# Fifth buffer group for the key pages of the sample attention, with a table-driven schedule of key units

A Trainium2 kernel in raw Bass, reviewed for correctness before it was run.

## The reference

~~~python
import functools
import jax, jax.numpy as jnp
from jax import lax
import numpy as np
D_MODEL = 2048
BATCH = 1
SEQ = 256
DEPTH = 1
DEC_BATCH = 8
DEC_SEQ = 4
PAST_LEN = 2048
PAGE_SIZE = 128
N_META = 16
ATTN_WIDTH = D_MODEL // 2
N_HEADS = 8
HEAD_DIM = ATTN_WIDTH // N_HEADS
N_KV_HEADS = 4
ROT_DIM = HEAD_DIM // 4
N_IDX_HEADS = 8
IDX_DIM = 64
IDX_ROT_DIM = IDX_DIM // 4
TOPK_MAX = 256
POOL_WIDTH = D_MODEL - ATTN_WIDTH
POOL_WINDOWS = (2, 4, 8, 16)
POOL_GROUP = POOL_WIDTH // len(POOL_WINDOWS)
POOL_CTX = max(POOL_WINDOWS) - 1
MIX_WIDTH = ATTN_WIDTH + POOL_WIDTH
D_FF = 5632
CONV_WIDTH = 3
ROPE_THETA = 500000.0
Q_BLOCK = 128
LN_EPS = 1e-5
DEEPNORM_ALPHA = (2.0 * DEPTH) ** 0.25
DEEPNORM_BETA = (8.0 * DEPTH) ** -0.25
IN_SIZES = (N_HEADS * HEAD_DIM, N_KV_HEADS * HEAD_DIM, N_KV_HEADS * HEAD_DIM,
            N_IDX_HEADS * IDX_DIM, IDX_DIM, N_IDX_HEADS, POOL_WIDTH)
IN_WIDTH = sum(IN_SIZES)
IN_OFFSETS = tuple(int(o) for o in np.cumsum(IN_SIZES)[:-1])
kernel_name = "hymba_dsa_pool_convffn_deepnorm_step"
def layer_norm(x, g, b):
    xf = x.astype(jnp.float32)
    mu = jnp.mean(xf, axis=-1, keepdims=True)
    var = jnp.mean(jnp.square(xf - mu), axis=-1, keepdims=True)
    y = (xf - mu) * lax.rsqrt(var + LN_EPS) * g.astype(jnp.float32) + b.astype(jnp.float32)
    return y.astype(x.dtype)
def rope_partial(x, pos, rot_dim):
    half = rot_dim // 2
    inv_freq = ROPE_THETA ** (-jnp.arange(half, dtype=jnp.float32) / half)
    ang = pos.astype(jnp.float32)[:, None] * inv_freq[None, :]
    cos = jnp.cos(ang)[:, None, :]
    sin = jnp.sin(ang)[:, None, :]
    xr = x[..., :rot_dim].astype(jnp.float32)
    x1, x2 = xr[..., :half], xr[..., half:]
    rot = jnp.concatenate([x1 * cos - x2 * sin, x2 * cos + x1 * sin], axis=-1).astype(x.dtype)
    return jnp.concatenate([rot, x[..., rot_dim:]], axis=-1)
def split_proj(x, w_in):
    h = jnp.einsum('btd,de->bte', x, w_in)
    B, T, _ = h.shape
    q, k, v, iq, ik, iw, p = jnp.split(h, IN_OFFSETS, axis=-1)
    return (q.reshape(B, T, N_HEADS, HEAD_DIM), k.reshape(B, T, N_KV_HEADS, HEAD_DIM),
            v.reshape(B, T, N_KV_HEADS, HEAD_DIM), iq.reshape(B, T, N_IDX_HEADS, IDX_DIM),
            ik, iw, p)
def index_scores(iq, iw, ik):
    s = jnp.einsum('bqhd,bsd->bqhs', iq, ik).astype(jnp.float32) * (IDX_DIM ** -0.5)
    w = iw.astype(jnp.float32) * (N_IDX_HEADS ** -0.5)
    return jnp.einsum('bqhs,bqh->bqs', jax.nn.relu(s), w)
def gather_rows(rows, idx):
    return jax.vmap(lambda r, i: r[i])(rows, idx)
def sparse_attend(q, k_sel, v_sel, valid):
    B, Q, H, Dh = q.shape
    kvh = k_sel.shape[3]
    qg = q.reshape(B, Q, kvh, H // kvh, Dh)
    s = jnp.einsum('bqgrd,bqkgd->bqgrk', qg, k_sel).astype(jnp.float32) * (Dh ** -0.5)
    s = jnp.where(valid[:, :, None, None, :], s, -jnp.inf)
    p = jax.nn.softmax(s, axis=-1).astype(v_sel.dtype)
    o = jnp.einsum('bqgrk,bqkgd->bqgrd', p, v_sel)
    return o.reshape(B, Q, H * Dh)
def prompt_attention(q, k, v, iq, ik, iw, topk):
    B, T = q.shape[:2]
    nb = -(-T // Q_BLOCK)
    pad = nb * Q_BLOCK - T
    key_pos = jnp.arange(T)
    def to_blocks(a):
        a = jnp.pad(a, [(0, 0), (0, pad)] + [(0, 0)] * (a.ndim - 2))
        return a.reshape((B, nb, Q_BLOCK) + a.shape[2:]).swapaxes(0, 1)
    def one_block(args):
        qb, iqb, iwb, pb = args
        score = index_scores(iqb, iwb, ik)
        score = jnp.where(key_pos[None, None, :] <= pb[None, :, None], score, -jnp.inf)
        _, idx = lax.top_k(score, topk)
        valid = idx <= pb[None, :, None]
        return sparse_attend(qb, gather_rows(k, idx), gather_rows(v, idx), valid)
    blocks_pos = jnp.arange(nb * Q_BLOCK).reshape(nb, Q_BLOCK)
    out = lax.map(one_block, (to_blocks(q), to_blocks(iq), to_blocks(iw), blocks_pos))
    return out.swapaxes(0, 1).reshape(B, nb * Q_BLOCK, -1)[:, :T]
def sample_attention(q, k, v, iq, ik, iw, pos, cache_k, cache_v, cache_idx_k, page_table, topk):
    DB, Q = q.shape[:2]
    past_ik = cache_idx_k[page_table].reshape(DB, PAST_LEN, IDX_DIM)
    ik_all = jnp.concatenate([past_ik, ik.astype(past_ik.dtype)], axis=1)
    key_pos = jnp.arange(PAST_LEN + Q)
    score = index_scores(iq, iw, ik_all)
    score = jnp.where(key_pos[None, None, :] <= pos[None, :, None], score, -jnp.inf)
    _, idx = lax.top_k(score, topk)
    valid = idx <= pos[None, :, None]
    in_past = idx < PAST_LEN
    ip = jnp.minimum(idx, PAST_LEN - 1)
    phys = jax.vmap(lambda pt, pg: pt[pg])(page_table, ip // PAGE_SIZE)
    off = ip % PAGE_SIZE
    inew = jnp.clip(idx - PAST_LEN, 0, Q - 1)
    sel = in_past[..., None, None]
    k_sel = jnp.where(sel, cache_k[phys, off], gather_rows(k, inew).astype(cache_k.dtype))
    v_sel = jnp.where(sel, cache_v[phys, off], gather_rows(v, inew).astype(cache_v.dtype))
    return sparse_attend(q.astype(k_sel.dtype), k_sel, v_sel, valid)
def multiscale_pool(p_ext, pos):
    Q = pos.shape[0]
    n_ctx = p_ext.shape[1] - Q
    B, _, C = p_ext.shape
    cs = jnp.concatenate([jnp.zeros((B, 1, C), jnp.float32),
                          jnp.cumsum(p_ext.astype(jnp.float32), axis=1)], axis=1)
    hi = cs[:, n_ctx + 1:]
    x_self = p_ext[:, n_ctx:].astype(jnp.float32)
    outs = []
    for g, w in enumerate(POOL_WINDOWS):
        c0, c1 = g * POOL_GROUP, (g + 1) * POOL_GROUP
        lo = cs[:, n_ctx + 1 - w: n_ctx + 1 - w + Q, c0:c1]
        cnt = jnp.minimum(w, pos + 1).astype(jnp.float32)[None, :, None]
        outs.append((hi[:, :, c0:c1] - lo) / cnt - x_self[:, :, c0:c1])
    return jnp.concatenate(outs, axis=-1).astype(p_ext.dtype)
def conv_ffn(x, u_prefix, w_up, conv_w, conv_b, w_down):
    u = jnp.einsum('btd,de->bte', x, w_up)
    u_ext = jnp.concatenate([u_prefix.astype(u.dtype), u], axis=1)
    Q = u.shape[1]
    c = conv_b
    for j in range(CONV_WIDTH):
        c = c + conv_w[j] * u_ext[:, j:j + Q]
    gate, val = jnp.split(c, 2, axis=-1)
    h = jax.nn.silu(gate) * val
    return jnp.einsum('btf,fd->btd', h, w_down), u_ext[:, -(CONV_WIDTH - 1):]
def trunk_layer(x, pos, pool_prefix, conv_prefix, attend, w_in, w_pool, pool_scale, w_out,
                ln1_g, ln1_b, w_up, conv_w, conv_b, w_down, ln2_g, ln2_b):
    q, k, v, iq, ik, iw, p = split_proj(x, w_in)
    q = rope_partial(q, pos, ROT_DIM)
    k = rope_partial(k, pos, ROT_DIM)
    iq = rope_partial(iq, pos, IDX_ROT_DIM)
    ik = rope_partial(ik[:, :, None, :], pos, IDX_ROT_DIM)[:, :, 0]
    a = attend(q, k, v, iq, ik, iw).astype(x.dtype)
    p_ext = jnp.concatenate([pool_prefix.astype(p.dtype), p], axis=1)
    pooled = multiscale_pool(p_ext, pos)
    B, Q, _ = pooled.shape
    m = jnp.einsum('bqgc,gce->bqge', pooled.reshape(B, Q, len(POOL_WINDOWS), POOL_GROUP),
                   w_pool).reshape(B, Q, POOL_WIDTH) * pool_scale
    mix = jnp.einsum('bqm,md->bqd', jnp.concatenate([a, m], axis=-1), w_out)
    x = layer_norm(DEEPNORM_ALPHA * x + mix, ln1_g, ln1_b)
    f, conv_state = conv_ffn(x, conv_prefix, w_up, conv_w, conv_b, w_down)
    x = layer_norm(DEEPNORM_ALPHA * x + f, ln2_g, ln2_b)
    return x, k, v, ik, p_ext[:, -POOL_CTX:], conv_state
def setup_inputs(seed: int = 0) -> dict:
    key = jax.random.key(seed)
    ks = jax.random.split(key, 24)
    n_pages = PAST_LEN // PAGE_SIZE
    n_used = DEC_BATCH * n_pages
    n_phys = n_used + max(1, n_used // 4)
    nrm = jax.random.normal
    f32 = jnp.float32
    page_table = jax.random.permutation(ks[0], n_phys)[:n_used].reshape(DEC_BATCH, n_pages).astype(jnp.int32)
    return {
        "x_prompt": nrm(ks[1], (BATCH, SEQ, D_MODEL), f32),
        "x_sample": nrm(ks[2], (DEC_BATCH, DEC_SEQ, D_MODEL), f32),
        "cache_k": nrm(ks[3], (DEPTH, n_phys, PAGE_SIZE, N_KV_HEADS, HEAD_DIM), f32),
        "cache_v": nrm(ks[4], (DEPTH, n_phys, PAGE_SIZE, N_KV_HEADS, HEAD_DIM), f32),
        "cache_idx_k": nrm(ks[5], (DEPTH, n_phys, PAGE_SIZE, IDX_DIM), f32),
        "state_pool": nrm(ks[6], (DEPTH, DEC_BATCH, POOL_CTX, POOL_WIDTH), f32),
        "state_conv": nrm(ks[7], (DEPTH, DEC_BATCH, CONV_WIDTH - 1, 2 * D_FF), f32),
        "page_table": page_table,
        "meta_tokens": nrm(ks[8], (N_META, D_MODEL), f32),
        "w_in": nrm(ks[9], (DEPTH, D_MODEL, IN_WIDTH), f32) * D_MODEL ** -0.5,
        "w_pool": nrm(ks[10], (DEPTH, len(POOL_WINDOWS), POOL_GROUP, POOL_GROUP), f32) * POOL_GROUP ** -0.5,
        "pool_scale": 1.0 + 0.02 * nrm(ks[11], (DEPTH, POOL_WIDTH), f32),
        "w_out": nrm(ks[12], (DEPTH, MIX_WIDTH, D_MODEL), f32) * (MIX_WIDTH ** -0.5) * DEEPNORM_BETA,
        "ln1_g": 1.0 + 0.02 * nrm(ks[13], (DEPTH, D_MODEL), f32),
        "ln1_b": 0.01 * nrm(ks[14], (DEPTH, D_MODEL), f32),
        "w_up": nrm(ks[15], (DEPTH, D_MODEL, 2 * D_FF), f32) * D_MODEL ** -0.5,
        "conv_w": nrm(ks[16], (DEPTH, CONV_WIDTH, 2 * D_FF), f32) * CONV_WIDTH ** -0.5,
        "conv_b": 0.01 * nrm(ks[17], (DEPTH, 2 * D_FF), f32),
        "w_down": nrm(ks[18], (DEPTH, D_FF, D_MODEL), f32) * (D_FF ** -0.5) * DEEPNORM_BETA,
        "ln2_g": 1.0 + 0.02 * nrm(ks[19], (DEPTH, D_MODEL), f32),
        "ln2_b": 0.01 * nrm(ks[20], (DEPTH, D_MODEL), f32),
    }
def reference(x_prompt, x_sample, cache_k, cache_v, cache_idx_k, state_pool, state_conv, page_table,
              meta_tokens, w_in, w_pool, pool_scale, w_out, ln1_g, ln1_b, w_up, conv_w, conv_b,
              w_down, ln2_g, ln2_b):
    B, S, D = x_prompt.shape
    DB, QS, _ = x_sample.shape
    T = N_META + S
    xp = jnp.concatenate([jnp.broadcast_to(meta_tokens.astype(x_prompt.dtype)[None], (B, N_META, D)),
                          x_prompt], axis=1)
    xs = x_sample
    pos_p = jnp.arange(T)
    pos_s = PAST_LEN + jnp.arange(QS)
    topk_p = min(TOPK_MAX, S // 4)
    topk_s = min(TOPK_MAX, (PAST_LEN + QS) // 4)
    kp_l, vp_l, ikp_l, poolp_l, convp_l = [], [], [], [], []
    ks_l, vs_l, iks_l, pools_l, convs_l = [], [], [], [], []
    for l in range(DEPTH):
        lw = (w_in[l], w_pool[l], pool_scale[l], w_out[l], ln1_g[l], ln1_b[l],
              w_up[l], conv_w[l], conv_b[l], w_down[l], ln2_g[l], ln2_b[l])
        attend_p = functools.partial(prompt_attention, topk=topk_p)
        attend_s = functools.partial(sample_attention, pos=pos_s, cache_k=cache_k[l], cache_v=cache_v[l],
                                     cache_idx_k=cache_idx_k[l], page_table=page_table, topk=topk_s)
        xp, kp, vp, ikp, poolp, convp = trunk_layer(
            xp, pos_p, jnp.zeros((B, POOL_CTX, POOL_WIDTH), xp.dtype),
            jnp.zeros((B, CONV_WIDTH - 1, 2 * D_FF), xp.dtype), attend_p, *lw)
        xs, ks_, vs_, iks, pools, convs = trunk_layer(
            xs, pos_s, state_pool[l], state_conv[l], attend_s, *lw)
        kp_l.append(kp); vp_l.append(vp); ikp_l.append(ikp); poolp_l.append(poolp); convp_l.append(convp)
        ks_l.append(ks_); vs_l.append(vs_); iks_l.append(iks); pools_l.append(pools); convs_l.append(convs)
    y_prompt = xp[:, N_META:]
    return (y_prompt, xs,
            jnp.stack(kp_l), jnp.stack(vp_l), jnp.stack(ikp_l), jnp.stack(poolp_l), jnp.stack(convp_l),
            jnp.stack(ks_l), jnp.stack(vs_l), jnp.stack(iks_l), jnp.stack(pools_l), jnp.stack(convs_l))
_drawn_inputs = setup_inputs
def setup_inputs(seed=0):
    import zlib
    import numpy as np
    out = dict(_drawn_inputs(seed))
    spreads = {}
    factors = {'pool_scale': 23.284,
     'ln1_b': 5.338,
     'conv_b': 8.0,
     'ln2_g': 8.421,
     'ln2_b': 16.681,
     'cache_k': 5.223,
     'cache_v': 4.117,
     'cache_idx_k': 4.386}
    for name, (base, spread) in spreads.items():
        noise = np.random.default_rng([zlib.crc32(name.encode()), seed]).standard_normal(out[name].shape)
        drawn = base * np.exp(spread * noise) if base else spread * noise
        out[name] = __import__('jax').numpy.asarray(drawn.astype(out[name].dtype))
    for name, factor in factors.items():
        out[name] = (out[name] * factor).astype(out[name].dtype)
    return out
~~~

## The kernel before

This version passed the check below.

Parts that the change does not touch are left out, as marked.

~~~python
import numpy as np
import concourse.bass as bass
from concourse import mybir
from contextlib import ExitStack
D = 2048
META, SEQ, DB, DQ = 16, 256, 8, 4
TP = META + SEQ
TS = DB * DQ
T = TP + TS
NH, KVH, HD = 8, 4, 128
IH, ID = 8, 64
PAST, PAGE = 2048, 128
NPG = PAST // PAGE
NPAGES = DB * NPG
NPHYS = NPAGES + NPAGES // 4
TOPK_P = min(256, SEQ // 4)
TOPK_S = min(256, (PAST + DQ) // 4)
PW, WINS = 1024, (2, 4, 8, 16)
CTX = 15
DFF = 5632
THETA = 500000.0
EPS = 1e-5
ALPHA = 2.0 ** 0.25
SCALE = HD ** -0.5
NEG = float(np.finfo(np.float32).min)
FAR = 1.0e30
KB = D // 128
FB = DFF // 128
CK, CW = 2, 512
RING = 3
IKW = ID + IH
IQ0, IK0, Q0 = 0, 8, 10
KS, PS, VS = 26, 34, 50
MO, AO = 58, 74
NOUT = 4
UP0, NUP = 90, DFF // 256
DN0, NDN = UP0 + 8 * NUP, 4
DNC = FB // CK
END = DN0 + DNC * NDN
SL_IQ, SL_Q, SL_K, SL_P, SL_V, SL_M, SL_A, SL_UP = 0, 1, 3, 4, 6, 7, 11, 15
SL_DN = SL_UP + NUP
M0 = META - 2
NQ = T - M0
NY = T - META
PT = TP - M0
NW = NQ + 2
KR, VR, VP = 16, 16, 6
NSTEP, UNIT = 8, 4
SEG = 544
NSEG = 4 * SEG
P_EXT = CTX + TP + DB * (CTX + DQ)
PS0 = CTX + TP
P_OUT = PS0 - CTX
U_EXT = PT + DB * (2 + DQ) + 4
UO = PT + DB * (2 + DQ) - 2
PQ = ((14, 104, 66, 0), (64, 104, 168, 66), (168, 104, 272, 234))
KC = (0, 102, 200, 272)
NEW = T - KC[2]
TURNED = ((0, 66, 0, 50, 0), (66, 102, 0, 104, 50), (168, 66, 38, 66, 154),
          (234, 102, 0, 104, 220), (336, 98, 0, 104, 324), (434, 72, 32, 72, 428))
TURN = ((58, (0, 1)), (59, (2, 3)), (60, (4, 5)), (61, (6, 7)), (62, ()))
FILL = {0: (63, (8,)), 1: (None, (9,)), 2: (64, (10,)), 3: (None, (11,)), 4: (None, (12,)), 5: (None, (13,)),
        6: (65, (14,)), 7: (None, (15,)), 8: (66, (16,)), 9: (None, (17,)), 10: (None, (18,)), 11: (67, (19,)),
        12: (68, (20,)), 13: (None, (21,)), 14: (69, (22,)), 15: (None, (23,)), 16: (None, (24,)), 17: (None, (25,)),
        18: (70, (26,)), 19: (None, (27,)), 20: (71, (28,)), 21: (None, (29, 30)), 22: (None, (31,)), 23: (None, ())}
CENTRE = (range(1, KB), tuple(k for k in range(3, KB) if k != 7))
AFFINE = (4, 10, 14)
GATHERED = 11
FIRST_GATHERED = (8, 4)
YS = 3
X1_AT = {5: (0,), 6: (1,), 7: (2, 3), 8: (4,), 9: (5,), 14: (6,), 15: (7,), 16: (8, 9), 17: (10,),
         22: (11,), 23: (12,), 24: (13, 14), 25: (15,)}
HFIRST = 34
def h_block(k):
    return (k + HFIRST) % FB
def slot_of(n):
    return n % RING
def loads(n):
    return n // RING + 1
def key_page(j):
    step, b, i = j // 16, j // UNIT % 4, j % UNIT
    return NPG * (4 * (step // 4) + b) + 4 * (step % 4) + i
def units_after(i):
    twice = (9, 12, 15, 18, 21, 25)
    if i < 3 or i == 7 or i > 29:
        return range(0)
    first = i - 3 - (i > 7) + sum(d < i for d in twice)
    return range(first, first + 1 + (i in twice))
def layer(nc, xT, w_iq, w_ik, w_in, w_out, w_up, w_down, kT_cache, v_cache, ik_cache, pages,
          pool_ctx, conv_ctx, w_pool, pool_scale, ln1, ln2, conv_p,
          ident_c, e8_c, sel_c, new_c, rope_c, count_c,
          yT, kT_out, vT_out, ikT_out, pT_out, cT_out):
    f32, f32r, i32 = mybir.dt.float32, mybir.dt.float32r, mybir.dt.int32
    ALU, ACT, AX = mybir.AluOpType, mybir.ActivationFunctionType, mybir.AxisListType
    at = [-(-nc.sbuf_base // 32) * 32]
    def region(size):
        start = at[0]
        at[0] += -(-size // 32) * 32
        return start
    def put(name, shape, dt=f32, where=None):
        if where is None:
            where = region(4 * int(np.prod(shape[1:])))
        return nc.alloc_sbuf_tensor_at(name, shape, dt, offset=where)
    xr = region(2 * KB * T * 4)
    x_hi = put("x_hi", [128, KB, T], f32r, xr)
    x_lo = put("x_lo", [128, KB, T], f32r, xr + KB * T * 4)
    p_tok = put("p_tok", [128, 2, 4, NPG, 32], f32, xr)
    p_new = put("p_new", [128, 2, 128], f32, xr + 2 * NPG * 512)
    v_ring_x = put("v_ring_x", [128, VR - VP, 512], f32, xr + 2 * NPG * 512 + 1024)
    ln_b = put("ln_b", [128, 9, NY], f32, xr)
    sq = put("sq", [128, KB, NQ], f32, xr + KB * T * 4)
# ... lines 112 to 133 left out
    cnt = put("cnt", [128, 4, 16], f32, e8_at)
    is_new = put("is_new", [128, 1])
    spread = put("spread", [128, 2, 128], f32r)
    second = at[0]
    r1 = region(2 * 8 * T * 4)
    x_raw = put("x_raw", [128, KB, T], f32, r1)
    junk = put("junk", [128, SEG], f32, r1)
    msum = put("msum", [128, 128], f32r, r1 + 4 * SEG)
    lmat = put("lmat", [128, 128], f32r, r1 + 4 * SEG + 512)
    mask = put("mask", [128, SEG], f32r, r1 + 4 * SEG + 1024)
    m_hi = put("m_hi", [128, 8, T], f32r, r1)
    m_lo = put("m_lo", [128, 8, T], f32r, r1 + 8 * T * 4)
    y_hi = put("y_hi", [128, KB, NW], f32r, r1)
    r2 = region(KB * T * 4)
    relu_s = put("relu_s", [128, 4, 2, 512], f32, r2)
    rope_i = put("rope_i", [128, 2, T], f32, r2 + 8192)
    iw_t = put("iw_t", [IH, T], f32, r2 + 8192 + 2432)
    k_ring = put("k_ring", [128, KR, 512], f32, r2 + 4 * KB * T - 2048 * KR)
    z1 = put("z1", [128, KB, T], f32, r2)
    r3 = region(2 * 8 * T * 4)
    ik_a = put("ik_a", [128, DB, 4, PAGE], f32, r3)
    pooled = put("pooled", [128, 8, T], f32, r3)
    wp_sb = put("wp_sb", [128, 4, 2, 256], f32, r3 + 8 * T * 4)
    a_hi = put("a_hi", [128, 8, T], f32r, r3)
    a_lo = put("a_lo", [128, 8, T], f32r, r3 + 8 * T * 4)
    r4 = region(8 * P_EXT * 4)
    iq_t = put("iq_t", [128, 4, T], f32, r4)
    iq_s = put("iq_s", [128, TS, IH], f32, r4 + 4864)
    relu_p = put("relu_p", [128, 4, 440], f32, r4 + 4864 + 1024)
    p_ext = put("p_ext", [128, 8, P_EXT], f32, r4)
    v_ring_p = put("v_ring_p", [128, VP, 512], f32, r4)
    r5 = region(2 * (PAST + TS) * 4)
    y_lo = put("y_lo", [128, KB, NW], f32r, r4)
    ik_b = put("ik_b", [128, DB, 4, PAGE], f32, r5)
    s_all = put("s_all", [128, 2, PAST + TS], f32, r5)
    o_sb = put("o_sb", [128, 2, 512], f32, r5)
    o_new = put("o_new", [128, 2, 512], f32, r5 + 4096)
    o_mix = put("o_mix", [128, 2, 128], f32, r5 + 8192)
    ln_a = put("ln_a", [128, 5, NQ], f32, r4 + KB * NW * 4)
    assert r4 + KB * NW * 4 + 5 * NQ * 4 <= r5 + 2 * (PAST + TS) * 4
    q_t = put("q_t", [128, NH, T])
    rq = region(4 * DB * NH * 16)
    q_pad = put("q_pad", [128, DB, NH, 16], f32, rq)
    v_more_a = put("v_more_a", [128, 3, 512], f32, r5 + 9216)
    v_more_b = put("v_more_b", [128, 512], f32, rq)
    q_new = put("q_new", [128, 2, NH, 16])
    stat = put("stat", [128, 18])
# ... lines 181 to 201 left out
    p_score = put("p_score", [128, 506])
    assert at[0] <= nc.sbuf_usable_end, at[0]
    at[0] = second
    h_hi = put("h_hi", [128, FB, NY], f32r)
    h_lo = put("h_lo", [128, FB, NY], f32r)
    c_state = put("c_state", [128, 2 * FB, 18])
    f2 = at[0]
    cp_sb = put("cp_sb", [128, 2 * FB, 4])
    u_ext = put("u_ext", [128, 4, U_EXT])
    conv = put("conv", [128, 4, UO + 2])
    gated = put("gated", [128, 2, UO + 2])
    w_gb = put("w_gb", [128, 4, 2])
    assert at[0] <= nc.sbuf_usable_end, at[0]
    z2 = put("z2", [128, KB, NY], f32, f2)
    assert f2 + KB * NY * 4 <= nc.sbuf_usable_end
    with ExitStack() as ctx:
        G = ctx.enter_context(nc.psum_tensor("G", [128, 4, 512], f32))
        A = ctx.enter_context(nc.psum_tensor("A", [128, 4, 512], f32))
        def sem(name):
            return ctx.enter_context(nc.semaphore(name))
        raw_in = [sem(f"raw_in{r}") for r in range(RING)]
        x_in = [sem(f"x_in{c}") for c in range(8)]
        consts_in, late_in, pages_in = sem("consts_in"), sem("late_in"), sem("pages_in")
        ik_in = [sem("ik_in_a"), sem("ik_in_b"), sem("ik_in_b2")]
        k_in = [sem(f"k_in{r}") for r in range(KR // UNIT)]
        v_first = [sem("v_first0"), sem("v_first1")]
        v_even = [sem(f"v_even{r}") for r in range(VR // UNIT + 1)]
        v_odd = [sem(f"v_odd{r}") for r in range(VR // UNIT + 1)]
        rows_out, v_out, p_out = sem("rows_out"), sem("v_out"), sem("p_out")
        x_high, x_low = sem("x_high"), sem("x_low")
        half_in = [sem("half_x_in"), sem("half_w_in")]
        next_half_in = [sem("next_half_x_in"), sem("next_half_w_in")]
        half_x_hi, half_x_lo, half_w_hi, half_w_lo = sem("half_x_hi"), sem("half_x_lo"), sem("half_w_hi"), sem("half_w_lo")
        hi_done, lo_done, chunk_used = sem("hi_done"), sem("lo_done"), sem("chunk_used")
        tile_done, g_free = sem("tile_done"), sem("g_free")
        preset = sem("preset")
        ik_kept, ik_roped = sem("ik_kept"), sem("ik_roped")
        iq_roped, iq_packed = sem("iq_roped"), sem("iq_packed")
        iw_turned, wtok_kept, wsel_kept = sem("iw_turned"), sem("wtok_kept"), sem("wsel_kept")
        s_raw, s_relu, s_sum, s_kept, s_new = sem("s_raw"), sem("s_relu"), sem("s_sum"), sem("s_kept"), sem("s_new")
        p_raw, p_relu, p_acc, p_causal = sem("p_raw"), sem("p_relu"), sem("p_acc"), sem("p_causal")
        counted, totalled, matrices = sem("counted"), sem("totalled"), sem("matrices")
        q_roped, k_roped, v_turned, v_kept = sem("q_roped"), sem("k_roped"), sem("v_turned"), sem("v_kept")
        qk_kept, k_used = sem("qk_kept"), sem("k_used")
        new_done, new_kept = sem("new_done"), sem("new_kept")
        windowed, pool_mm, m_high, m_split = sem("windowed"), sem("pool_mm"), sem("m_high"), sem("m_split")
        s_masked, new_rep = sem("s_masked"), sem("new_rep")
        pa_s, pa_m, pa_e, pa_n = sem("pa_s"), sem("pa_m"), sem("pa_e"), sem("pa_n")
# ... lines 250 to 261 left out
        mean_kept, var_done, sd_done, rstd_kept, rstd_mm = (
            sem("mean_kept"), sem("var_done"), sem("sd_done"), sem("rstd_kept"), sem("rstd_mm"))
        centred, scaled, normed, normed_dve, x1_hi, x1_lo = (
            sem("centred"), sem("scaled"), sem("normed"), sem("normed_dve"), sem("x1_hi"), sem("x1_lo"))
        state_put, ctx_put, tail_put, conv_a, conv_v, silu_done, gated_done = (
            sem("state_put"), sem("ctx_put"), sem("tail_put"), sem("conv_a"), sem("conv_v"), sem("silu_done"), sem("gated_done"))
        h_high, h_split, residual = sem("h_high"), sem("h_split"), sem("residual")
        dve_own, act_own = sem("dve_own"), sem("act_own")
        block = ctx.enter_context(nc.Block())
        def wait_tile(eng, s, j, last):
            if j < 3:
                eng.wait_ge(tile_done, 3 * s + j + 1)
            else:
                eng.wait_ge(chunk_used, last + 1)
        def samples(ap, width, lo, n):
            return ap.rearrange("p (b w) -> p b w", w=width)[:, :, lo:lo + n]
        def page_numbers(engine, first):
            return nc.values_load_multi_w_load_instructions(pt_sb[0:1, first:first + UNIT], engines=[engine],
                                                            min_val=0, max_val=NPHYS - 1)[1]
        def load_index_group(eng, kind, b, j):
            for i, r in enumerate(page_numbers(kind, NPG * b + 8 * j + 4)):
                eng.dma_start(ik_b[64 * j:64 * j + 64, b, i, :],
                              ik_cache[bass.ds(r, 1)].rearrange("a p n -> p (a n)")).then_inc(ik_in[1], 16)
        def load_key_unit(eng, kind, u):
            if u == 0:
                eng.wait_ge(x_low, 8)
            if 1 <= u < 4:
                eng.wait_ge(s_sum, 2)
                eng.wait_ge(wsel_kept, 2)
                eng.wait_ge(iq_roped, 4)
                eng.wait_ge(ik_roped, 1)
            if u >= 4:
                eng.wait_ge(k_used, u - 3)
            for i, r in enumerate(page_numbers(kind, key_page(UNIT * u))):
                eng.dma_start(k_ring[:, UNIT * (u % 4) + i, :],
                              kT_cache[bass.ds(r, 1)].rearrange("a p n -> p (a n)")).then_inc(k_in[u % 4], 16)
        def value_group(u):
            return (u - 2) % 4 if u < 9 else (4, 3, 0, 1, 2)[(u - 9) % 5]
        def value_turns(u):
            return 1 if u < 2 else sum(value_group(w) == value_group(u) for w in range(2 + u % 2, u + 1, 2))
        def value_slot(u, i):
            if u < 2:
                return k_ring[:, KR // 2 + UNIT * u + i, :]
            if value_group(u) == 4:
                return v_more_a[:, i, :] if i < 3 else v_more_b[:]
            slot = UNIT * value_group(u) + i
            return v_ring_p[:, slot, :] if slot < VP else v_ring_x[:, slot - VP, :]
        def value_landed(u):
            return v_first[u] if u < 2 else (v_even, v_odd)[u % 2][value_group(u)]
        def load_value_unit(eng, kind, u):
            if u < 2:
                eng.wait_ge(k_used, 31 + u)
            if u in (2, 3):
                eng.wait_ge(windowed, 8)
                eng.wait_ge(p_out, 16)
            if 3 <= u < 6:
                eng.wait_ge(chunk_used, MO)
            if 6 <= u < 9:
                eng.wait_ge(v_used, u - 3)
            if u == 9:
                eng.wait_ge(pn_t, 1)
            if u >= 10:
                eng.wait_ge(v_used, u - 4)
            for i, r in enumerate(page_numbers(kind, UNIT * u)):
                eng.dma_start(value_slot(u, i),
                              v_cache[bass.ds(r, 1)].rearrange("a p n -> p (a n)")).then_inc(value_landed(u), 16)
        def weight_chunk(n):
            if n < IK0:
# ... lines 330 to 343 left out
        def _(sp):
            def load_chunk(n):
                if n >= RING:
                    sp.wait_ge(lo_done, n - RING + 1)
                if n < RING or n >= MO:
                    sp.dma_start(raw[:, slot_of(n), :], weight_chunk(n)).then_inc(raw_in[slot_of(n)], 16)
            def load_x(c):
                sp.dma_start(x_raw[:, CK * c:CK * c + CK, :].rearrange("p k t -> p (k t)"),
                             xT[:, CK * T * c:CK * T * (c + 1)]).then_inc(x_in[c], 16)
            SPE = mybir.EngineType.SP
# ... lines 354 to 356 left out
            sp.dma_start(raw[:, 0, CW:2 * CW], w_iq[:, 0, CW:2 * CW]).then_inc(raw_in[0], 16)
            sp.dma_start(pt_sb[:], pages).then_inc(pages_in, 16)
            sp.dma_start(x_raw[:, 2, :], xT[:, 2 * T:3 * T]).then_inc(next_half_in[0], 16)
            sp.dma_start(raw[:, 1, 0:CW], w_iq[:, 1, 0:CW]).then_inc(next_half_in[1], 16)
# ... lines 361 to 366 left out
            for n in range(RING, KS + RING):
                load_chunk(n)
                if n < 7:
                    load_x(n + 1)
                if n == 7:
                    sp.wait_ge(pages_in, 16)
                if 7 <= n < 21:
                    b, j = groups.pop(0)
                    load_index_group(sp, SPE, b, j)
                if n == 20:
                    sp.wait_ge(iw_turned, 1)
                    for dst, src in ((ln1_sb[:], ln1), (ln2_sb[:], ln2), (psc[:], pool_scale), (cnt[:], count_c)):
                        sp.dma_start(dst, src).then_inc(late_in, 16)
                    sp.dma_start(p_state[:], pool_ctx[:, :, PS0:P_EXT]).then_inc(late_in, 16)
                    sp.wait_ge(ik_kept, 3)
                    sp.dma_start(ikT_out, ik_d[0:ID, :]).then_inc(rows_out, 16)
            load_key_unit(sp, SPE, 0)
            for i in range(32):
                load_chunk(KS + RING + i)
                if i == 8:
                    sp.wait_ge(s_raw, 8)
                    sp.dma_start(wp_sb[:], w_pool).then_inc(late_in, 16)
                if i < 3:
                    load_key_unit(sp, SPE, i + 1)
                for u in units_after(i - 1):
                    if u + 4 < 32:
                        load_key_unit(sp, SPE, u + 4)
                if i == 25:
                    sp.wait_ge(g_free, 4 * (SL_P + 2))
                    sp.dma_start(pT_out, p_ext[:, :, P_OUT:P_EXT]).then_inc(p_out, 16)
                if i == 29:
                    load_value_unit(sp, SPE, 0)
                if i == 31:
                    load_value_unit(sp, SPE, 2)
            def load_residual(s):
                if s:
                    sp.wait_ge(g_free, 4 * (SL_M + s))
                else:
                    sp.wait_ge(rows_out, 16)
                    sp.wait_ge(s_masked, 1)
                for j in range(4):
                    k = 4 * s + j
                    sp.dma_start(x_m[j][:], xT[:, k * T + M0:k * T + T]).then_inc(x_in[4 + s], 16)
            load_value_unit(sp, SPE, 4)
            load_chunk(61)
            sp.wait_ge(g_free, 4 * (SL_V + 1))
            sp.dma_start(vT_out, v_t[:]).then_inc(v_out, 16)
            load_residual(0)
            for f, units in TURN:
                if f > 58:
                    load_chunk(f + RING)
                for u in units:
                    if u > 1 and u % 2 == 0:
                        load_value_unit(sp, SPE, u + 4)
            for i in range(3 * NH):
                f, units = FILL[i]
                if f is not None:
                    load_chunk(f + RING)
                if f in (63, 67, 71):
                    load_residual((f - 59) // 4)
                for u in units:
                    if u + 4 < 32 and u % 2 == 0:
                        load_value_unit(sp, SPE, u + 4)
            for n in range(75, UP0 + RING):
                load_chunk(n)
# ... lines 432 to 448 left out
            for k, n in [(k, 2) for k in range(0, KB - 2, 2)] + [(KB - 2, 1), (KB - 1, 1)]:
                by_dve = sum(b < k + n for b in AFFINE)
                sp.wait_ge(normed, k + n - by_dve)
                if by_dve:
# ... lines 453 to 456 left out
        def _(pe):
            def three(out, hi, lo, xh, xl, start, stop):
                pe.matmul(out, hi, xh, start=start, stop=False)
                pe.matmul(out, hi, xl, start=False, stop=False)
                return pe.matmul(out, lo, xh, start=False, stop=stop)
            def chunk(n, s, k0, first, last, rhs, width, between=None):
                c = slot_of(n)
                pe.wait_ge(lo_done, n + 1)
                for j in range(4):
                    if k0 == first and s:
                        pe.wait_ge(g_free, 4 * (s - 1) + j + 1)
                    for k in range(k0, k0 + CK):
                        o = CW * (k - k0) + 128 * j
                        xh, xl = rhs(k)
                        mm = three(G[:, j, 0:width], w_hi[:, c, o:o + 128], w_lo[:, c, o:o + 128], xh, xl,
                                   k == first, k == last)
                    if j == 3:
                        mm.then_inc(chunk_used, 1)
                    elif k0 + CK - 1 == last:
                        mm.then_inc(tile_done, 1)
                    if j == 2 and between is not None:
                        between()
            def chunk_by_block(n, s, k0, first, rhs, width, ready):
                c = slot_of(n)
                for k in range(k0, k0 + CK):
                    ready(k)
                    for j in range(4):
                        if k == first and s:
                            pe.wait_ge(g_free, 4 * (s - 1) + j + 1)
                        o = CW * (k - k0) + 128 * j
                        xh, xl = rhs(k)
                        mm = three(G[:, j, 0:width], w_hi[:, c, o:o + 128], w_lo[:, c, o:o + 128], xh, xl,
                                   k == first, False)
                mm.then_inc(chunk_used, 1)
            def x_all(k):
# ... lines 492 to 528 left out
            def score_raw(e):
# ... lines 530 to 539 left out
                for m in range(4):
                    b = 4 * g + m
                    for half in range(2):
# ... lines 543 to 546 left out
                        if m == 3:
                            mm.then_inc(s_raw, 1)
            def score_sum():
                pe.wait_ge(s_relu, 8)
# ... lines 551 to 557 left out
            for c in range(8):
# ... lines 559 to 561 left out
                if c == 5:
                    score_sum()
                    pe.wait_ge(ik_kept, 3)
                    for g in range(2):
                        for m in range(4):
                            b = 4 * g + m
                            mm = pe.matmul(A[32 * m:32 * m + 32, 2, 32 * g:32 * g + 32],
                                           iq_s[0:64, DQ * b:DQ * b + DQ, :], ik_d[0:64, TP:T], start=True, stop=True)
                    mm.then_inc(s_raw, 1)
                if c == 6:
                    pe.wait_ge(s_relu, 9)
                    for g in range(2):
                        mm = pe.matmul(A[96:128, 0, 0:TS], wsel[:, g, :], relu_s[:, 0, g, 0:TS],
                                       start=g == 0, stop=g == 1)
                    mm.then_inc(s_sum, 1)
            def prompt_index(h):
                if h < 2:
                    pe.wait_ge(s_kept, 1)
                    pe.wait_ge(s_relu, 9)
                else:
                    pe.wait_ge(p_relu, h - 1)
                o = 64 * (h % 2)
                for t0, n, keys, col in PQ[1:]:
                    mm = pe.matmul(A[0:n, 1 + h % 2, col - PQ[1][3]:col - PQ[1][3] + keys], iq_t[o:o + 64, h // 2, t0:t0 + n],
                                   ik_d[o:o + 64, 0:keys], start=True, stop=True)
                mm.then_inc(p_raw, 1)
            def total(it, matrix):
                pe.wait_ge(counted, it + 1)
                if it == 0:
                    pe.wait_ge(matrices, 1)
                pe.matmul(A[:, 3, 0:2], matrix[:], tally[:], start=True, stop=True).then_inc(totalled, 1)
            def sample_scores(w):
                step, u = w // 4, w % 4
                b, slot = 4 * (step // 4) + u, UNIT * w % KR
                bank = step % 2
                if w == 0:
                    pe.wait_ge(q_padded, DB + 1)
                    pe.wait_ge(s_new, 1)
                if w == 4:
                    pe.wait_ge(p_relu, IH)
                if step >= 2 and u == 0:
                    pe.wait_ge(qk_kept, step - 1)
                pe.wait_ge(k_in[w % 4], 16 * UNIT * (w // 4 + 1))
                for h in range(KVH):
                    mm = pe.matmul(A[32 * h:32 * h + 32, bank, :], q_pad[:, b, 2 * h:2 * h + 2, :],
                                   k_ring[:, slot:slot + UNIT, 128 * h:128 * h + 128],
                                   start=u == 0, stop=u == 3)
                mm.then_inc(k_used, 1)
            def spread_mask(k, bank):
                c = k % 4
                pe.matmul(A[:, bank, :], spread[32 * c:32 * c + 32, k // 4, :], mask[32 * c:32 * c + 32, 0:512],
                          start=True, stop=True).then_inc(mask_rep, 1)
            def pool_map(g):
                pe.wait_ge(windowed, 2 * g + 2)
                for e in range(2):
                    for c in range(2):
                        mm = pe.matmul(A[:, 2 + e, 0:NQ], wp_sb[:, g, c, 128 * e:128 * e + 128],
                                       pooled[:, 2 * g + c, M0:T], start=c == 0, stop=c == 1)
                    mm.then_inc(pool_mm, 1)
            def first_masks():
                pe.wait_ge(s_masked, 1)
                pe.wait_ge(new_kept, 1)
                spread_mask(0, 3)
                spread_mask(1, 2)
            def fourth_mask():
                pe.wait_ge(mask_added, 2)
                spread_mask(3, 2)
            def new_mask():
                pe.wait_ge(mask_added, 4)
# ... lines 631 to 694 left out
            def prompt_turn(n):
# ... lines 696 to 698 left out
                else:
                    pe.wait_ge(on_kept, 2)
                for o, keys, first, queries, col in TURNED:
                    out, part = A[0:keys, 1, col:col + queries], prob[0:104, o:o + keys]
                    if queries == 104:
                        mm = pe.transpose(out, part, ident[0:104, 0:104])
                    else:
                        mm = pe.matmul(out, part, ident[0:104, first:first + queries], start=True, stop=True)
                mm.then_inc(pa_t, 1)
            def prompt_apply(p):
# ... lines 709 to 713 left out
                last = A[:, 1, 0:208].rearrange("p (h c) -> p h c", h=2)
                for i, (_, keys, first, queries, col) in enumerate(TURNED):
                    chunk_of_keys = (0, 0, 1, 0, 1, 2)[i]
                    to = out[:, :, 50 * (i > 0) + first:50 * (i > 0) + first + queries] if i < 3 else last[:, :, first:first + queries]
                    mm = pe.matmul(to, v_tok[0:keys, chunk_of_keys, h:h + 128], prob_t[0:keys, :, col:col + queries],
                                   start=chunk_of_keys == 0, stop=i in (0, 2, 5))
# ... lines 720 to 750 left out
            def sample_apply(w):
# ... lines 752 to 754 left out
                pe.wait_ge((pt_act, pt_dve)[u % 2], 2 * (b // 4) + u // 2 + 1)
                pe.wait_ge(value_landed(w), 16 * UNIT * value_turns(w))
                for i in range(UNIT):
                    mm = pe.matmul(A[32 * i:32 * i + 32, 2, :], p_tok[:, b // 4, b % 4, UNIT * u + i, :],
                                   value_slot(w, i), start=u == 0, stop=u == 3)
                mm.then_inc(v_used, 1)
# ... lines 761 to 802 left out
            def fill(i):
                f, units = FILL[i]
                done = [w for w in FILL[i - 1][1] if w % 4 == 3] if i else []
                if f is not None:
                    m_chunk(f)
                for w in done:
# ... lines 809 to 832 left out
            def first_sums():
                pe.wait_ge(g_free, 4 * SL_UP)
                for acc, src, ready, squares_done, bank in ((1, z1q, z_gathered, 0, 1), (2, sq, sq_gathered, KB, 2)):
                    pe.wait_ge(ready, 1)
                    if squares_done:
                        pe.wait_ge(squared, squares_done)
                    first = FIRST_GATHERED[acc - 1]
                    for k in range(first, 16):
                        q = 32 * (k % 4)
                        mm = pe.matmul(A[q:q + 32, bank, 0:NQ], ones[:, 0:32], ln_a[:, acc] if k == first else src[:, k, :],
                                       start=k < first + 4, stop=k >= 12)
                    mm.then_inc(part_mm, 1)
            def first_spread():
# ... lines 846 to 915 left out
        def _(pool):
            PL = mybir.EngineType.Pool
# ... lines 918 to 926 left out
            for g, b in [(0, b) for b in range(DB)] + [(1, 0)]:
                for j in range(2):
                    for i, r in enumerate(page_numbers(PL, NPG * b + 8 * j + 4 * g)):
                        pool.dma_start((ik_a, ik_b)[g][64 * j:64 * j + 64, b, i, :],
                                       ik_cache[bass.ds(r, 1)].rearrange("a p n -> p (a n)")).then_inc(ik_in[2 * g], 16)
            pool.memset(is_new[:], 1.0).then_inc(preset, 1)
            pool.wait_ge(preset, 8)
# ... lines 934 to 1000 left out
        def _(act):
# ... lines 1002 to 1076 left out
            def score_relu(e):
# ... lines 1078 to 1081 left out
                for half in range(2):
                    act.wait_ge(s_raw, 2 * e + half + 1)
                    act.activation(relu_s[:, 2 * half + e // 2, e % 2, :], A[:, 2 + half, :], ACT.Relu).then_inc(s_relu, 1)
            keep_q(SL_Q, Q0 + 7)
# ... lines 1086 to 1089 left out
            hi(25)
            act.wait_ge(s_raw, 9)
            act.wait_ge(s_sum, 1)
            act.activation(relu_s[:, 0, :, 0:TS], A[:, 2, 0:2 * TS].rearrange("p (g t) -> p g t", g=2),
# ... lines 1094 to 1107 left out
            def keep_scores(b):
                act.wait_ge(k_used, 4 * (b + 1))
                act.activation(s_all[:, b // 4, 512 * (b % 4):512 * (b % 4) + 512], A[:, b % 2, :],
                               ACT.Copy).then_inc(qk_kept, 1)
# ... lines 1112 to 1115 left out
            def keep_map(g):
                if g == 0:
                    act.wait_ge(k_used, 30)
                for m in (2 * g, 2 * g + 1):
                    act.wait_ge(pool_mm, m + 1)
# ... lines 1121 to 1207 left out
            def fill(i):
                f, units = FILL[i]
                if f is not None:
                    hi(f + 2)
                if i and 15 in FILL[i - 1][1]:
# ... lines 1213 to 1356 left out
            for i in range(NUP):
                for c in range(10, 18):
# ... lines 1359 to 1376 left out
                    if d == 3:
                        gate_high(i)
                    for k in X1_AT.get(8 * i + c, ()):
                        x1_high(k)
                    if n < DN0 + 6:
# ... lines 1382 to 1397 left out
        def _(dve):
# ... lines 1399 to 1612 left out
            for i in range(32):
# ... lines 1614 to 1643 left out
                        count(thr, ALU.is_gt, 32)
                if 4 <= i < 8:
                    index_head(2 * (i - 4))
                    index_head(2 * (i - 4) + 1)
                if i in (9, 11, 13, 15):
                    rope_key((i - 9) // 2)
                if i >= 20:
                    lo(KS + 2 + i)
                if i == 20:
                    dve.wait_ge(totalled, 33)
                    then(dve.tensor_scalar(left, tot, -1.0, float(TOPK_S), ALU.mult, ALU.add))
                    dve.tensor_scalar(sc[:], sc[:], thr, 0.0, ALU.is_equal, ALU.add,
                                      accum_out=tally[:, 0:1]).then_inc(counted, 1)
                    dve.wait_ge(counted, 34)
                    then(dve.tensor_tensor_scan(ties[:], sc[:], sc[:], 0.0, ALU.add, ALU.max))
                    dve.wait_ge(totalled, 34)
                    then(dve.tensor_tensor(left, left, tot, ALU.subtract))
                    then(dve.scalar_tensor_tensor(out=sc[:], in0=ties[:], scalar=left, in1=sc[:], op0=ALU.is_le, op1=ALU.mult))
                    then(dve.tensor_tensor(sc[:], sc[:], junk[:], ALU.add))
                    dve.tensor_scalar(mask[:], sc[:], FAR, -FAR, ALU.mult, ALU.add).then_inc(s_masked, 1)
                    dve.wait_ge(k_roped, KVH)
                    dve.wait_ge(late_in, 96)
                if i == 21:
                    windows(0)
                    windows(1)
                if i == 22:
                    mask_add(0)
                    mask_add(1)
                    windows(2)
                if i == 23:
                    mask_add(2)
                    mask_add(3)
                    windows(3)
                if i == 24:
                    new_add()
                    mask_add(4)
                    row_top(0)
                    windows(4)
                if i == 25:
                    mask_add(5)
                    windows(5)
                if i == 26:
                    windows(6)
                if i == 27:
                    mask_add(6)
                    windows(7)
                if i == 28:
# ... lines 1691 to 1742 left out
            def fill(i):
                f, _ = FILL[i]
                if f is not None:
                    lo(f + 2)
                    if f % 4 == 1:
# ... lines 1748 to 1888 left out
            def x1_blocks(c):
                for k in X1_AT.get(c, ()):
                    x1_rest(k)
            def x1_next(c):
                for k in X1_AT.get(c + 1, ()):
                    x1_scale(k)
            x1_next(4)
# ... lines 1896 to 1987 left out
def constants():
# ... lines 1989 to 1999 left out
    pos = np.concatenate([np.arange(TP), PAST + np.tile(np.arange(DQ), DB)]).astype(f)
# ... lines 2001 to 2012 left out
def kernel(x_prompt, x_sample, cache_k, cache_v, cache_idx_k, state_pool, state_conv, page_table,
# ... lines 2014 to 2016 left out
    from concourse.bass_utils import run_bass_kernel_spmd
    a = {k: np.asarray(v) for k, v in locals().items() if k not in ("bacc", "run_bass_kernel_spmd")}
    def chunks(w):
        k, n = w.shape
# ... lines 2021 to 2034 left out
    ins = dict(
# ... lines 2036 to 2038 left out
        w_out=chunks(a["w_out"][0]), w_up=chunks(a["w_up"][0][:, order]), w_down=chunks(a["w_down"][0]),
        kT_cache=np.ascontiguousarray(a["cache_k"][0].transpose(0, 3, 2, 1)).reshape(NPHYS, 128, 512),
        v_cache=np.ascontiguousarray(a["cache_v"][0]).reshape(NPHYS, 128, 512),
        ik_cache=np.ascontiguousarray(a["cache_idx_k"][0].transpose(0, 2, 1)),
        pages=np.ascontiguousarray(a["page_table"].reshape(1, NPAGES)),
        pool_ctx=pool_ctx, conv_ctx=conv_ctx,
        w_pool=np.ascontiguousarray(a["w_pool"][0].reshape(4, 2, 128, 256).transpose(2, 0, 1, 3)),
# ... lines 2046 to 2053 left out
    args = [nc.dram_tensor(f"in_{n}", v.shape, mybir.dt.from_np(v.dtype), kind="ExternalInput").ap()
            for n, v in ins.items()]
    args += [nc.dram_tensor(f"out_{n}", s, mybir.dt.float32, kind="ExternalOutput").ap() for n, s in outs.items()]
    layer(nc, *args)
    r = run_bass_kernel_spmd(nc, [{f"in_{n}": v for n, v in ins.items()}], core_ids=[0]).results[0]
    o = {n: np.asarray(r[f"out_{n}"]) for n in outs}
    def rows(t):
# ... lines 2061 to 2071 left out
~~~

## The change

The change gives the cached-key stream one more four-page group, `k_more`, in SBUF that lies idle between the index scores and the pooling windows. Units 4 to 18 rotate over five groups, and the others over the four groups of `k_ring`. The table `KEYS_AT` replaces the old formula for when the key units run between weight chunks. Each load waits for the previous unit of its own group, and each group has its own landing semaphore.

~~~diff
--- before.py
+++ after.py
@@ -79,14 +79,25 @@
     return n // RING + 1
 def key_page(j):
     step, b, i = j // 16, j // UNIT % 4, j % UNIT
     return NPG * (4 * (step // 4) + b) + 4 * (step % 4) + i
+KEYS_AT = {4: 2, 6: 2, 9: 2, 10: 2, 12: 2, 14: 2, 15: 2, 17: 2, 18: 2, 20: 2, 21: 2, 22: 1, 23: 1, 24: 1, 25: 2, 26: 1,
+           27: 2, 28: 1, 29: 1}
+FIVE = range(4, 19)
 def units_after(i):
-    twice = (9, 12, 15, 18, 21, 25)
-    if i < 3 or i == 7 or i > 29:
-        return range(0)
-    first = i - 3 - (i > 7) + sum(d < i for d in twice)
-    return range(first, first + 1 + (i in twice))
+    first = sum(n for at, n in KEYS_AT.items() if at < i)
+    return range(first, first + KEYS_AT.get(i, 0))
+def key_group(u):
+    if u in FIVE:
+        return (4, 0, 1, 2, 3)[(u - 4) % 5]
+    return u % 4 if u < 4 else (u - 19) % 4
+def key_turns(u):
+    return sum(key_group(w) == key_group(u) for w in range(u + 1))
+def key_before(u):
+    before = [w for w in range(u) if key_group(w) == key_group(u)]
+    return before[-1] if before else None
+def key_next(u):
+    return [w for w in range(u + 1, 32) if key_before(w) == u]
 def layer(nc, xT, w_iq, w_ik, w_in, w_out, w_up, w_down, kT_cache, v_cache, ik_cache, pages,
           pool_ctx, conv_ctx, w_pool, pool_scale, ln1, ln2, conv_p,
           ident_c, e8_c, sel_c, new_c, rope_c, count_c,
           yT, kT_out, vT_out, ikT_out, pT_out, cT_out):
@@ -153,8 +164,9 @@
     r3 = region(2 * 8 * T * 4)
     ik_a = put("ik_a", [128, DB, 4, PAGE], f32, r3)
     pooled = put("pooled", [128, 8, T], f32, r3)
     wp_sb = put("wp_sb", [128, 4, 2, 256], f32, r3 + 8 * T * 4)
+    k_more = put("k_more", [128, UNIT, 512], f32, r3)
     a_hi = put("a_hi", [128, 8, T], f32r, r3)
     a_lo = put("a_lo", [128, 8, T], f32r, r3 + 8 * T * 4)
     r4 = region(8 * P_EXT * 4)
     iq_t = put("iq_t", [128, 4, T], f32, r4)
@@ -222,9 +234,9 @@
         raw_in = [sem(f"raw_in{r}") for r in range(RING)]
         x_in = [sem(f"x_in{c}") for c in range(8)]
         consts_in, late_in, pages_in = sem("consts_in"), sem("late_in"), sem("pages_in")
         ik_in = [sem("ik_in_a"), sem("ik_in_b"), sem("ik_in_b2")]
-        k_in = [sem(f"k_in{r}") for r in range(KR // UNIT)]
+        k_in = [sem(f"k_in{r}") for r in range(KR // UNIT + 1)]
         v_first = [sem("v_first0"), sem("v_first1")]
         v_even = [sem(f"v_even{r}") for r in range(VR // UNIT + 1)]
         v_odd = [sem(f"v_odd{r}") for r in range(VR // UNIT + 1)]
         rows_out, v_out, p_out = sem("rows_out"), sem("v_out"), sem("p_out")
@@ -281,21 +293,25 @@
         def load_index_group(eng, kind, b, j):
             for i, r in enumerate(page_numbers(kind, NPG * b + 8 * j + 4)):
                 eng.dma_start(ik_b[64 * j:64 * j + 64, b, i, :],
                               ik_cache[bass.ds(r, 1)].rearrange("a p n -> p (a n)")).then_inc(ik_in[1], 16)
+        def key_slot(u, i):
+            return k_more[:, i, :] if key_group(u) == 4 else k_ring[:, UNIT * key_group(u) + i, :]
         def load_key_unit(eng, kind, u):
             if u == 0:
                 eng.wait_ge(x_low, 8)
             if 1 <= u < 4:
                 eng.wait_ge(s_sum, 2)
                 eng.wait_ge(wsel_kept, 2)
                 eng.wait_ge(iq_roped, 4)
                 eng.wait_ge(ik_roped, 1)
-            if u >= 4:
-                eng.wait_ge(k_used, u - 3)
+            if u == 4:
+                eng.wait_ge(s_raw, 4)
+            if key_before(u) is not None:
+                eng.wait_ge(k_used, key_before(u) + 1)
             for i, r in enumerate(page_numbers(kind, key_page(UNIT * u))):
-                eng.dma_start(k_ring[:, UNIT * (u % 4) + i, :],
-                              kT_cache[bass.ds(r, 1)].rearrange("a p n -> p (a n)")).then_inc(k_in[u % 4], 16)
+                eng.dma_start(key_slot(u, i),
+                              kT_cache[bass.ds(r, 1)].rearrange("a p n -> p (a n)")).then_inc(k_in[key_group(u)], 16)
         def value_group(u):
             return (u - 2) % 4 if u < 9 else (4, 3, 0, 1, 2)[(u - 9) % 5]
         def value_turns(u):
             return 1 if u < 2 else sum(value_group(w) == value_group(u) for w in range(2 + u % 2, u + 1, 2))
@@ -387,11 +403,13 @@
                     sp.wait_ge(s_raw, 8)
                     sp.dma_start(wp_sb[:], w_pool).then_inc(late_in, 16)
                 if i < 3:
                     load_key_unit(sp, SPE, i + 1)
+                if i == 3:
+                    load_key_unit(sp, SPE, 4)
                 for u in units_after(i - 1):
-                    if u + 4 < 32:
-                        load_key_unit(sp, SPE, u + 4)
+                    for w in key_next(u):
+                        load_key_unit(sp, SPE, w)
                 if i == 25:
                     sp.wait_ge(g_free, 4 * (SL_P + 2))
                     sp.dma_start(pT_out, p_ext[:, :, P_OUT:P_EXT]).then_inc(p_out, 16)
                 if i == 29:
@@ -591,21 +609,22 @@
                     pe.wait_ge(matrices, 1)
                 pe.matmul(A[:, 3, 0:2], matrix[:], tally[:], start=True, stop=True).then_inc(totalled, 1)
             def sample_scores(w):
                 step, u = w // 4, w % 4
-                b, slot = 4 * (step // 4) + u, UNIT * w % KR
+                b, slot = 4 * (step // 4) + u, UNIT * key_group(w)
+                pages = k_more[:] if key_group(w) == 4 else k_ring[:, slot:slot + UNIT, :]
                 bank = step % 2
                 if w == 0:
                     pe.wait_ge(q_padded, DB + 1)
                     pe.wait_ge(s_new, 1)
                 if w == 4:
                     pe.wait_ge(p_relu, IH)
                 if step >= 2 and u == 0:
                     pe.wait_ge(qk_kept, step - 1)
-                pe.wait_ge(k_in[w % 4], 16 * UNIT * (w // 4 + 1))
+                pe.wait_ge(k_in[key_group(w)], 16 * UNIT * key_turns(w))
                 for h in range(KVH):
                     mm = pe.matmul(A[32 * h:32 * h + 32, bank, :], q_pad[:, b, 2 * h:2 * h + 2, :],
-                                   k_ring[:, slot:slot + UNIT, 128 * h:128 * h + 128],
+                                   pages[:, :, 128 * h:128 * h + 128],
                                    start=u == 0, stop=u == 3)
                 mm.then_inc(k_used, 1)
             def spread_mask(k, bank):
                 c = k % 4
@@ -1663,8 +1682,9 @@
                     dve.tensor_scalar(mask[:], sc[:], FAR, -FAR, ALU.mult, ALU.add).then_inc(s_masked, 1)
                     dve.wait_ge(k_roped, KVH)
                     dve.wait_ge(late_in, 96)
                 if i == 21:
+                    dve.wait_ge(k_used, 15)
                     windows(0)
                     windows(1)
                 if i == 22:
                     mask_add(0)
~~~

## The check

The check is the build for the chip, then a run in the instruction-level simulator with its race detector on. The run must end, and the outputs must be finite and agree with the reference within bounds. The ways it can end:

A. it passes
B. a data race: two accesses to the same memory (SBUF, PSUM or DRAM) that nothing orders, a PSUM bank conflict among them
C. a semaphore race: a wait that different increments can meet, or an increment or clear that is not ordered with a wait and can change what the wait sees
D. deadlock or hang: instructions wait on each other for ever, whether the build finds the cycle, the simulator stops, or the run times out
E. NaN or inf turns up in an output or on the way
F. wrong values: finite, but they differ from the reference by more than the check allows
G. a read of memory that was never written or still holds another tile's data, or an access out of bounds
H. the build refuses the kernel: no space, an operand or instruction that the hardware rules do not allow, or a check of the builder such as low-precision accumulation
I. the chip stops the program with an error

## The review, before the run

**Schedule.** `KEYS_AT` has thirteen entries of 2 and six of 1, so it covers 32 units. Unit 14 runs at i=17, units 28 and 29 at i=27, unit 30 at 28 and unit 31 at 29.

**Loads.**
- Units 0 to 4 are explicit. Every later unit has exactly one predecessor through `key_before`, so `key_next` issues each once; `key_next(14)` is empty.
- SP issues each load before PE needs it. Units 9, 19, 29 and 31 are issued at SP i=10, 18, 26 and 27, and used at PE i=12, 20, 27 and 29. No cycle seen.

**`k_in` counts.** A group's next load waits for `k_used` of its predecessor, so only one unit per group is in flight. That matches the one-semaphore-per-slot advice in the Trainium skill, "DMA: Bandwidth & Descriptors". `16 * UNIT * key_turns(w)` gives 64, 128, 192 for units 4, 9, 14 and 512 for unit 31. Exact.

**`k_more` against its neighbours.**
- It takes r3+0 to 8192. `wp_sb` starts at r3+9728, so there is no overlap.
- `ik_a` is read by PE before `s_sum`. SP has already waited `s_sum` 2 for units 1 to 3, and unit 4 also waits `s_raw` 4.
- `pooled` overlaps it. The last reader is unit 14, and `dve.wait_ge(k_used, 15)` precedes `windows(0)`. Unit 14 is at PE i=17, so this wait cannot hang.

**PSUM.** Banks still follow `step % 2`, with `qk_kept` and `p_relu` guarding reuse. The local name `pages` shadows the parameter only inside `sample_scores`. Slicing the access pattern again has precedent in `samples`.

**Tenants that follow `k_ring`.** The mapping of the last units changed. With `(u - 19) % 4`, unit 28 is in group 1, 29 in group 2, 30 in group 3 and 31 in group 0. Formerly 28 to 31 sat in groups 0 to 3.

- Value units 0 and 1 reuse groups 2 and 3 after `k_used` 31 and 32. The last key units there are now 29 and 30. Safe.
- `k_ring` starts at r2 + 19456 − 32768, which is r1+6144. Group 0 is r1+6144 to 14336; group 1 is r1+14336 to 22528.
- `m_hi` is r1+0 to 9728 and `m_lo` is r1+9728 to 19456. Group 0 therefore overlaps `m_hi` blocks 5 to 7 and `m_lo` blocks 0 to 3. `m_lo` block 0, r1+9728 to 10944, falls in the second and third pages of group 0.

The guard is in `keep_map`: `if g == 0: act.wait_ge(k_used, 30)`. Under the old mapping, 30 was exactly the release of units 28 and 29, the last tenants of groups 0 and 1. Units 30 and 31 lay in r2, clear of the map.

Now 30 completions leave unit 31 unread in group 0. Its DMA is allowed from `k_used` 28, and PE reads it at i=29. The map's low parts may be written into those pages while the DMA lands or PE reads. The guard needs 32.

**What could still save it.** The call sites of `pool_map`, the split into `m_lo` and the ACT order are not visible. If `pool_map(0)` or the `m_lo` write always follows unit 31, for instance behind the last `mask_add`, the overlap is ordered. However, `pool_map` itself waits only on `windowed`. An explicit wait for 30 also suggests that the map was meant to start before the last two units. The windows are finished at DVE i=27, and the map is needed from chunk 58 onward, which favours an early start.

**Numerics.** The same products accumulate in the same order per bank, so no change beyond a possible overwrite.

The place that deserves the least trust is the `k_used` threshold in `keep_map`, together with `key_group(31) == 0`.

Chances: A 27%, B 62%, C 2%, D 3%, E 1%, F 3%, G 1%, H 1%, I 0%.

Forecast: B

## The result

The version failed with a data race.

~~~text
RaceCondition: Single-core race (core 0)
WRITE(m_lo_86) without proper synchronization with prior op WRITE(k_ring_91) that updates k_in0 to 480, but this WRITE only waited on k_in0 >= 448. The prior op is SDMA packets on HWDGE queue of SP (qSPDynamicHW) engines 0,1,2,3,4,5,6,7,8,9,10,11,12,13,14,15 (#205 on engine 0).
Prior Instruction I-2883 :  SP DMACopy out=[dt.float32@k_ring_91_set+512:[[8192, 128], [1, 512]], R64[SP_bcreg0_lo:SP_bcreg0_hi]] in=[dt.float32@in_kT_cache_set:R[SP_tmp_2881][[512, 128], [1, 512]], R64[SP_bcreg0_lo:SP_bcreg0_hi]] queue=qSPDynamicHW mode=Copy oob_is_err=True cce_op=AluOpType.bypass single_packet=False ant_dge_precooked=True  update:S[k_in0]+=16
Current Instruction I-20136 : DVE TensorScalarPtr wait:S[m_high]>=1 out=[dt.float32r@m_lo_86_set+14:[[2432, 128], [1, 290]]] in=[dt.float32@A_set+1024:[[2048, 128], [1, 290]], dt.float32@psc_63_set:[[8, 128], [1, 1]], dt.float32@m_hi_85_set+14:[[2432, 128], [1, 290]]] op0=AluOpType.mult reverse0=False op1=AluOpType.subtract reverse1=False apply_transpose=False is_tensor_scalar_addr=False is_scalar_tensor_tensor=True is_tensor_tensor_scan=False negate_second_output=False  update:S[m_split]++1
~~~

## The repair

A later version passed the same check. Against the failing version:

~~~diff
--- before.py
+++ after.py
@@ -76,26 +76,26 @@
 def slot_of(n):
     return n % RING
 def loads(n):
     return n // RING + 1
 def key_page(j):
     step, b, i = j // 16, j // UNIT % 4, j % UNIT
     return NPG * (4 * (step // 4) + b) + 4 * (step % 4) + i
 KEYS_AT = {4: 2, 6: 2, 9: 2, 10: 2, 12: 2, 14: 2, 15: 2, 17: 2, 18: 2, 20: 2, 21: 2, 22: 1, 23: 1, 24: 1, 25: 2, 26: 1,
            27: 2, 28: 1, 29: 1}
-FIVE = range(4, 19)
+FIVE = range(4, 20)
 def units_after(i):
     first = sum(n for at, n in KEYS_AT.items() if at < i)
     return range(first, first + KEYS_AT.get(i, 0))
 def key_group(u):
     if u in FIVE:
         return (4, 0, 1, 2, 3)[(u - 4) % 5]
-    return u % 4 if u < 4 else (u - 19) % 4
+    return u % 4
 def key_turns(u):
     return sum(key_group(w) == key_group(u) for w in range(u + 1))
 def key_before(u):
     before = [w for w in range(u) if key_group(w) == key_group(u)]
     return before[-1] if before else None
 def key_next(u):
     return [w for w in range(u + 1, 32) if key_before(w) == u]
 def layer(nc, xT, w_iq, w_ik, w_in, w_out, w_up, w_down, kT_cache, v_cache, ik_cache, pages,
           pool_ctx, conv_ctx, w_pool, pool_scale, ln1, ln2, conv_p,
@@ -1677,19 +1677,19 @@
                     then(dve.tensor_tensor_scan(ties[:], sc[:], sc[:], 0.0, ALU.add, ALU.max))
                     dve.wait_ge(totalled, 34)
                     then(dve.tensor_tensor(left, left, tot, ALU.subtract))
                     then(dve.scalar_tensor_tensor(out=sc[:], in0=ties[:], scalar=left, in1=sc[:], op0=ALU.is_le, op1=ALU.mult))
                     then(dve.tensor_tensor(sc[:], sc[:], junk[:], ALU.add))
                     dve.tensor_scalar(mask[:], sc[:], FAR, -FAR, ALU.mult, ALU.add).then_inc(s_masked, 1)
                     dve.wait_ge(k_roped, KVH)
                     dve.wait_ge(late_in, 96)
                 if i == 21:
-                    dve.wait_ge(k_used, 15)
+                    dve.wait_ge(k_used, 20)
                     windows(0)
                     windows(1)
                 if i == 22:
                     mask_add(0)
                     mask_add(1)
                     windows(2)
                 if i == 23:
                     mask_add(2)
                     mask_add(3)
~~~

## Which parts matter

Each of these was run through the same check:

- only the part of the repair at lines 85 to 85 (from `FIVE = range(4, 19)`) of the failing version: failed with a data race, as before
- only the part of the repair at lines 92 to 92 (from `return u % 4 if u < 4 else (u - 19) % 4`) of the failing version: passed the check
- only the part of the repair at lines 1686 to 1686 (from `dve.wait_ge(k_used, 15)`) of the failing version: failed with a data race, as before

## Why

**The cause.** The new mapping `return u % 4 if u < 4 else (u - 19) % 4` moves the last key units to other groups of `k_ring`. Units 28, 29, 30 and 31 now sit in groups 1, 2, 3 and 0. Before the change they sat in groups 0, 1, 2 and 3. The line `act.wait_ge(k_used, 30)` in `keep_map` was left as it was. It still releases the memory on the assumption that units 28 and 29 are the last tenants of groups 0 and 1.

**The overlap.** `k_ring` starts at r2 + 19456 − 32768, which is r1+6144. Page 1 of group 0 is therefore r1+8192 to r1+10240. `m_lo` starts at r1+9728. The write in the message begins at element 14 and covers 290 floats, which is r1+9784 to r1+10944. The two share r1+9784 to r1+10240.

**The message.** Group 0 holds units 0, 5, 10, 15, 19, 23, 27 and 31, each adding 64 to `k_in[0]`.
- Unit 27 brings the count to 448, and the four pages of unit 31 bring it to 464, 480, 496 and 512.
- The prior write updates `k_in0` to 480 at `k_ring` offset 512, so it is the second page of unit 31.
- SP may issue it once `k_used` reaches 28, because `key_before(31)` is 27.
- For `k_in[0]`, thirty completions on PE prove no more than that unit 27's wait for 448 has passed. PE waits for 512 just before unit 31, whose completion is `k_used` 32.
- The DVE instruction waits on `m_high`, reads `A` at element 1024 (bank 2, the first pool output) and writes block 0 of `m_lo`. Nothing orders it behind the landing of unit 31.

The line that increments `m_high` is left out. The 448 fits a chain through `keep_map`'s wait for 30, though any `k_used` threshold from 28 to 31 would give the same number.

**The repair.** Changing line 92 to `return u % 4` passed alone. Units 28 to 31 return to groups 0 to 3. A `k_used` of 30 again covers the last tenants of groups 0 and 1. Groups 2 and 3 start at r1+22528, beyond the end of `m_lo` at r1+19456. This is a real cure, since the existing wait now proves that the memory is free. Value units 0 and 1 wait for 31 and 32, which are again the exact releases of units 30 and 31.

`FIVE = range(4, 20)` alone failed with a data race. Unit 31 stays in group 0 under it, and unit 19 becomes a reader of `k_more` that `dve.wait_ge(k_used, 15)` does not cover. That run's message is not shown, so which pair it reported is open.

`dve.wait_ge(k_used, 20)` alone also failed. It guards `pooled` over `k_more`, not the map over `k_ring`.

These two lines belong together. With line 92 alone, units 18 and 19 both fall in group 3, so unit 19 cannot load until unit 18 is used. Putting unit 19 in `k_more` avoids that, and the windows must then wait for 20 completions.

Raising the wait in `keep_map` to 32 would also cover unit 31, provided the hidden chain to `m_high` runs through that wait. That is not run, and its effect on progress or speed is not settled.

## On a chip

By the code, yes: unit 31's page could land on top of finished `m_lo` values and spoil the pooled branch, or `m_lo` could replace keys before PE reads them and spoil attention scores. The Trainium skill, "DMA: Bandwidth & Descriptors", says only the full completion count shows that data has landed, and here the writer had no such wait; how often the timing would do harm on a chip is not shown.

## The review in hindsight

The review named the cause and the right letter. The deciding step was to list the last tenant of each group after the mapping changed and to hold it against an unchanged threshold: "Now 30 completions leave unit 31 unread in group 0."

Its byte arithmetic was confirmed. It put block 0 of `m_lo` in the second and third pages of group 0, and the tool named the second page. It also stated correctly that unit 31's load is allowed from `k_used` 28.

It kept 27% for a pass because the `pool_map` call sites and the split into `m_lo` are left out, which was a fair limit. It proposed a wait of 32. The repair restored the mapping of the last units instead and left the wait at 30.

## What to carry to other kernels

When a change permutes which unit uses which buffer slot, list the last tenant of every slot before and after, and check every later reuse of that memory against the list. A counting wait such as `k_used` 30 encodes the old order, and it can become too weak without its own line changing. Include buffers of other names placed over the same bytes, and work out their byte ranges. Exact counts between the ring's own loads and their readers do not by themselves protect the tenants that follow the ring.
